# Finer-grained triangular-solve combine step, retimed solve, modulation-sum and last-head events, and the hidden-state store moved to the sync queue

A Trainium2 kernel in Tile, reviewed for correctness before it was run.

## The reference

~~~python
import jax, jax.numpy as jnp
from jax import lax
import numpy as np
D_MODEL = 1024
BATCH = 1
SEQ = 1024
DEPTH = 1
GLA_HEADS = 4
GLA_DK = D_MODEL // 2 // GLA_HEADS
GLA_DV = D_MODEL // GLA_HEADS
GLA_RANK = 16
GLA_GATE_NORM = 16.0
GDN_HEADS = 8
GDN_DK = D_MODEL // GDN_HEADS
GDN_DV = D_MODEL // GDN_HEADS
CONV_K = 4
CHUNK = 64
D_FF = 4 * D_MODEL
EPS = 1e-6
GLA_QK = GLA_HEADS * GLA_DK
GLA_V = GLA_HEADS * GLA_DV
GDN_QK = GDN_HEADS * GDN_DK
GDN_V = GDN_HEADS * GDN_DV
GDN_CONV_DIM = 2 * GDN_QK + GDN_V
IN_WIDTHS = (GLA_QK, GLA_QK, GLA_V, GLA_V, GLA_RANK,
             GDN_CONV_DIM, GDN_V, GDN_HEADS, GDN_HEADS,
             D_MODEL, D_MODEL)
IN_DIM = 2 * GLA_QK + 2 * GLA_V + GLA_RANK + GDN_CONV_DIM + GDN_V + 2 * GDN_HEADS + 2 * D_MODEL
kernel_name = 'hybrid_gla_gdn_gated_merge_block'
def rms_norm(x, w):
    xf = x.astype(jnp.float32)
    y = xf * lax.rsqrt(jnp.mean(xf * xf, axis=-1, keepdims=True) + EPS)
    return (y * w.astype(jnp.float32)).astype(x.dtype)
def l2_norm(x):
    xf = x.astype(jnp.float32)
    return (xf * lax.rsqrt(jnp.sum(xf * xf, axis=-1, keepdims=True) + EPS)).astype(x.dtype)
def causal_short_conv(x, w):
    s = x.shape[1]
    k = w.shape[0]
    xp = jnp.pad(x, ((0, 0), (k - 1, 0), (0, 0)))
    y = xp[:, 0:s] * w[0]
    for j in range(1, k):
        y = y + xp[:, j:j + s] * w[j]
    return y
def to_chunks(t):
    b, s, h = t.shape[:3]
    t = t.reshape((b, s // CHUNK, CHUNK, h) + t.shape[3:])
    return jnp.moveaxis(t, 3, 1)
def from_chunks(t):
    b, h, n, c, d = t.shape
    return jnp.transpose(t, (0, 2, 3, 1, 4)).reshape(b, n * c, h, d)
def gla_chunked(q, k, v, gk):
    out_dtype = v.dtype
    dk = q.shape[-1]
    q = to_chunks(q.astype(jnp.float32)) * (dk ** -0.5)
    k = to_chunks(k.astype(jnp.float32))
    v = to_chunks(v.astype(jnp.float32))
    b = jnp.cumsum(to_chunks(gk.astype(jnp.float32)), axis=3)
    b_last = b[:, :, :, -1:, :]
    q_dec = q * jnp.exp(b)
    k_inv = k * jnp.exp(-b)
    causal = jnp.tril(jnp.ones((CHUNK, CHUNK), dtype=bool))
    att = jnp.einsum('bhnid,bhnjd->bhnij', q_dec, k_inv)
    att = jnp.where(causal, att, 0.0)
    o_intra = jnp.einsum('bhnij,bhnjv->bhniv', att, v)
    k_state = k * jnp.exp(b_last - b)
    dec = jnp.exp(b_last[:, :, :, 0, :])
    def step(state, inp):
        qd, ks, vv, dc = inp
        o = jnp.einsum('bhcd,bhdv->bhcv', qd, state)
        state = dc[..., None] * state + jnp.einsum('bhcd,bhcv->bhdv', ks, vv)
        return state, o
    bsz, h = q.shape[0], q.shape[1]
    s0 = jnp.zeros((bsz, h, dk, v.shape[-1]), jnp.float32)
    xs = (jnp.moveaxis(q_dec, 2, 0), jnp.moveaxis(k_state, 2, 0),
          jnp.moveaxis(v, 2, 0), jnp.moveaxis(dec, 2, 0))
    _, o_inter = lax.scan(step, s0, xs)
    o = o_intra + jnp.moveaxis(o_inter, 0, 2)
    return from_chunks(o).astype(out_dtype)
def gated_delta_chunked(q, k, v, beta, g):
    out_dtype = v.dtype
    dk = q.shape[-1]
    q = to_chunks(q.astype(jnp.float32)) * (dk ** -0.5)
    k = to_chunks(k.astype(jnp.float32))
    v = to_chunks(v.astype(jnp.float32))
    beta = to_chunks(beta.astype(jnp.float32))
    gc = jnp.cumsum(to_chunks(g.astype(jnp.float32)), axis=-1)
    causal = jnp.tril(jnp.ones((CHUNK, CHUNK), dtype=bool))
    strict = jnp.tril(jnp.ones((CHUNK, CHUNK), dtype=bool), k=-1)
    diff = gc[..., :, None] - gc[..., None, :]
    decay_mat = jnp.exp(jnp.where(causal, diff, -jnp.inf))
    kb = k * beta[..., None]
    a_mat = jnp.where(strict, jnp.einsum('bhnid,bhnjd->bhnij', kb, k) * decay_mat, 0.0)
    eye = jnp.eye(CHUNK, dtype=jnp.float32)
    rhs = jnp.concatenate([v * beta[..., None], kb * jnp.exp(gc)[..., None]], axis=-1)
    sol = lax.linalg.triangular_solve(a_mat + eye, rhs, left_side=True, lower=True)
    dv = v.shape[-1]
    u = sol[..., :dv]
    w = sol[..., dv:]
    att = jnp.einsum('bhnid,bhnjd->bhnij', q, k) * decay_mat
    q_dec = q * jnp.exp(gc)[..., None]
    g_last = gc[..., -1]
    k_state = k * jnp.exp(g_last[..., None] - gc)[..., None]
    dec = jnp.exp(g_last)
    def step(state, inp):
        qd, at, uu, ww, ks, dc = inp
        v_new = uu - jnp.einsum('bhcd,bhdv->bhcv', ww, state)
        o = jnp.einsum('bhcd,bhdv->bhcv', qd, state) + jnp.einsum('bhij,bhjv->bhiv', at, v_new)
        state = dc[..., None, None] * state + jnp.einsum('bhcd,bhcv->bhdv', ks, v_new)
        return state, o
    bsz, h = q.shape[0], q.shape[1]
    s0 = jnp.zeros((bsz, h, dk, dv), jnp.float32)
    xs = tuple(jnp.moveaxis(t, 2, 0) for t in (q_dec, att, u, w, k_state, dec))
    _, o = lax.scan(step, s0, xs)
    return from_chunks(jnp.moveaxis(o, 0, 2)).astype(out_dtype)
def hybrid_layer(x, c, ada_w, ada_b, pre_mix_w, post_mix_w, pre_mlp_w, post_mlp_w,
                 w_in, gla_w_lr, gla_b_lr, gla_onorm_w, gdn_conv_w, gdn_a_log, gdn_dt_bias,
                 gdn_onorm_w, w_branch_gla, w_branch_gdn, w_out, mlp_w1, mlp_w2):
    bsz, s, d = x.shape
    mod = jax.nn.silu(c) @ ada_w + ada_b
    shift1, scale1, gate1, shift2, scale2, gate2 = [m[:, None, :] for m in jnp.split(mod, 6, axis=-1)]
    h = rms_norm(x, pre_mix_w) * (1.0 + scale1) + shift1
    proj = h @ w_in
    idx = [int(i) for i in np.cumsum(np.array(IN_WIDTHS))[:-1]]
    (a_q, a_k, a_v, a_g, a_lr, d_qkv, d_g, d_beta, d_a, m_a, m_d) = jnp.split(proj, idx, axis=-1)
    a_gk = jax.nn.log_sigmoid(a_lr @ gla_w_lr + gla_b_lr) / GLA_GATE_NORM
    o_a = gla_chunked(a_q.reshape(bsz, s, GLA_HEADS, GLA_DK),
                      a_k.reshape(bsz, s, GLA_HEADS, GLA_DK),
                      a_v.reshape(bsz, s, GLA_HEADS, GLA_DV),
                      a_gk.reshape(bsz, s, GLA_HEADS, GLA_DK))
    o_a = rms_norm(o_a, gla_onorm_w) * jax.nn.silu(a_g.reshape(bsz, s, GLA_HEADS, GLA_DV))
    y_a = o_a.reshape(bsz, s, GLA_V) @ w_branch_gla
    d_qkv = jax.nn.silu(causal_short_conv(d_qkv, gdn_conv_w))
    d_q, d_k, d_v = jnp.split(d_qkv, [GDN_QK, 2 * GDN_QK], axis=-1)
    d_q = l2_norm(d_q.reshape(bsz, s, GDN_HEADS, GDN_DK))
    d_k = l2_norm(d_k.reshape(bsz, s, GDN_HEADS, GDN_DK))
    beta = jax.nn.sigmoid(d_beta)
    g = -jnp.exp(gdn_a_log) * jax.nn.softplus(d_a + gdn_dt_bias)
    o_d = gated_delta_chunked(d_q, d_k, d_v.reshape(bsz, s, GDN_HEADS, GDN_DV), beta, g)
    o_d = rms_norm(o_d, gdn_onorm_w) * jax.nn.silu(d_g.reshape(bsz, s, GDN_HEADS, GDN_DV))
    y_d = o_d.reshape(bsz, s, GDN_V) @ w_branch_gdn
    merged = jax.nn.sigmoid(m_a) * y_a + jax.nn.sigmoid(m_d) * y_d
    x = x + gate1 * rms_norm(merged @ w_out, post_mix_w)
    h2 = rms_norm(x, pre_mlp_w) * (1.0 + scale2) + shift2
    y = jnp.square(jax.nn.relu(h2 @ mlp_w1)) @ mlp_w2
    x = x + gate2 * rms_norm(y, post_mlp_w)
    return x
def setup_inputs(seed: int = 0) -> dict:
    key = jax.random.key(seed)
    ks = jax.random.split(key, 24)
    L, D = DEPTH, D_MODEL
    f32 = jnp.float32
    def nrm(k, shape, scale):
        return jax.random.normal(k, shape, f32) * scale
    def gain(k, n):
        return 1.0 + 0.02 * jax.random.normal(k, (L, n), f32)
    dt = jnp.exp(jax.random.uniform(ks[13], (L, GDN_HEADS), f32, np.log(1e-3), np.log(1e-1)))
    return {
        'x': jax.random.normal(ks[0], (BATCH, SEQ, D), f32),
        'c': jax.random.normal(ks[1], (BATCH, D), f32),
        'ada_w': nrm(ks[2], (L, D, 6 * D), D ** -0.5),
        'ada_b': nrm(ks[3], (L, 6 * D), 0.02),
        'pre_mix_w': gain(ks[4], D),
        'post_mix_w': gain(ks[5], D),
        'pre_mlp_w': gain(ks[6], D),
        'post_mlp_w': gain(ks[7], D),
        'w_in': nrm(ks[8], (L, D, IN_DIM), D ** -0.5),
        'gla_w_lr': nrm(ks[9], (L, GLA_RANK, GLA_QK), GLA_RANK ** -0.5),
        'gla_b_lr': nrm(ks[10], (L, GLA_QK), 0.1),
        'gla_onorm_w': gain(ks[11], GLA_DV),
        'gdn_conv_w': nrm(ks[12], (L, CONV_K, GDN_CONV_DIM), CONV_K ** -0.5),
        'gdn_a_log': jnp.log(jax.random.uniform(ks[14], (L, GDN_HEADS), f32, 1.0, 16.0)),
        'gdn_dt_bias': dt + jnp.log(-jnp.expm1(-dt)),
        'gdn_onorm_w': gain(ks[15], GDN_DV),
        'w_branch_gla': nrm(ks[16], (L, GLA_V, D), GLA_V ** -0.5),
        'w_branch_gdn': nrm(ks[17], (L, GDN_V, D), GDN_V ** -0.5),
        'w_out': nrm(ks[18], (L, D, D), D ** -0.5),
        'mlp_w1': nrm(ks[19], (L, D, D_FF), D ** -0.5),
        'mlp_w2': nrm(ks[20], (L, D_FF, D), D_FF ** -0.5),
    }
def reference(x, c, ada_w, ada_b, pre_mix_w, post_mix_w, pre_mlp_w, post_mlp_w,
              w_in, gla_w_lr, gla_b_lr, gla_onorm_w, gdn_conv_w, gdn_a_log, gdn_dt_bias,
              gdn_onorm_w, w_branch_gla, w_branch_gdn, w_out, mlp_w1, mlp_w2):
    for l in range(DEPTH):
        x = hybrid_layer(x, c, ada_w[l], ada_b[l], pre_mix_w[l], post_mix_w[l], pre_mlp_w[l],
                         post_mlp_w[l], w_in[l], gla_w_lr[l], gla_b_lr[l], gla_onorm_w[l],
                         gdn_conv_w[l], gdn_a_log[l], gdn_dt_bias[l], gdn_onorm_w[l],
                         w_branch_gla[l], w_branch_gdn[l], w_out[l], mlp_w1[l], mlp_w2[l])
    return x
_drawn_inputs = setup_inputs
def setup_inputs(seed=0):
    import zlib
    import numpy as np
    out = dict(_drawn_inputs(seed))
    spreads = {}
    factors = {'pre_mix_w': 3.241,
     'post_mix_w': 4.996,
     'pre_mlp_w': 19.06,
     'post_mlp_w': 24.034,
     'gla_onorm_w': 31.208,
     'gdn_onorm_w': 32.409,
     'gla_b_lr': 3.012}
    for name, (base, spread) in spreads.items():
        noise = np.random.default_rng([zlib.crc32(name.encode()), seed]).standard_normal(out[name].shape)
        drawn = base * np.exp(spread * noise) if base else spread * noise
        out[name] = __import__('jax').numpy.asarray(drawn.astype(out[name].dtype))
    for name, factor in factors.items():
        out[name] = (out[name] * factor).astype(out[name].dtype)
    return out
~~~

## The kernel before

This version passed the check below.

Parts that the change does not touch are left out, as marked.

~~~python
from contextlib import ExitStack, nullcontext
import concourse.bass as bass
import concourse.tile as tile
from concourse import mybir
from concourse.masks import make_identity
from concourse._compat import with_exitstack
F32 = mybir.dt.float32
F32R = mybir.dt.float32r
I32 = mybir.dt.int32
U32 = mybir.dt.uint32
AF = mybir.ActivationFunctionType
ALU = mybir.AluOpType
PSUM = bass.MemoryType.PSUM
DRAM = bass.MemoryType.DRAM
D = 1024
S = 1024
NT = 8
EPS = 1e-6
C_AQ, C_AK, C_AV, C_AG, C_LR = 0, 512, 1024, 2048, 3072
C_DQ, C_DK, C_DV, C_DG, C_BETA, C_DA, C_MA, C_MD = 3088, 4112, 5136, 6160, 7184, 7192, 7200, 8224
N4, NWT, NHD, NSL = 30, 8, 4, 2
class InOrder:
# ... lines 23 to 37 left out
def block_kernel(ctx: ExitStack, tc: tile.TileContext, x, c, ada_w, ada_b, pre_mix_w, post_mix_w,
# ... lines 39 to 44 left out
    cp = ctx.enter_context(tc.tile_pool(name="cp", bufs=1))
    sm = ctx.enter_context(tc.tile_pool(name="sm", bufs=3))
    w4 = ctx.enter_context(tc.tile_pool(name="w4", bufs=1))
    rp = ctx.enter_context(tc.tile_pool(name="rp", bufs=2))
    pm = ctx.enter_context(tc.tile_pool(name="pm", bufs=2, space=PSUM))
    pa = ctx.enter_context(tc.tile_pool(name="pa", bufs=4, space=PSUM))
    dr = ctx.enter_context(tc.tile_pool(name="dr", bufs=1, space=DRAM))
    V, A, G, T = engines = [InOrder(tc, e) for e in (nc.vector, nc.scalar, nc.gpsimd, nc.tensor)]
    DMA, ST = InOrder(tc, nc.sync), nc.scalar
# ... lines 54 to 58 left out
    def t4(shape=(128, 1024), dt=F32, p="t", tag="w4"):
        return w4.tile(list(shape), dt, tag=tag, name=nm(p), bufs=tag_bufs[tag])
    def pmt():
        return pm.tile([128, 1024], F32, tag="pm", name=nm("pm"))
    def pat(shape=(128, 512)):
        return pa.tile(list(shape), F32, tag="pa", name=nm("pa"))
# ... lines 65 to 82 left out
    def small(n, p="s", bufs=3, dt=F32):
        return sm.tile([128, n], dt, tag=f"{p}{n}", name=nm(p), bufs=bufs)
# ... lines 85 to 118 left out
    ident = cp.tile([128, 128], F32, name="ident")
# ... lines 120 to 123 left out
    onesR = cp.tile([128, 128], F32R, name="onesR")
# ... lines 125 to 130 left out
    al = cp.tile([64, 1], F32, name="al")
    dtb = cp.tile([64, 1], F32, name="dtb")
# ... lines 133 to 138 left out
    quad = cp.tile([128, 4, 32], F32, name="quad")
    for a in range(0, 128, 32):
        V.tensor_copy(quad[a:a + 32], ident[a:a + 32, a:a + 32].unsqueeze(1).to_broadcast([32, 4, 32]))
    vcol = cp.tile([128, 95], F32, name="vcol")
    ccol = cp.tile([128, 96], F32, name="ccol")
    sh1 = cp.tile([128, 8], F32, name="sh1")
    am1 = cp.tile([128, 8], F32, name="am1")
    sh2 = cp.tile([128, 8], F32, name="sh2")
    am2 = cp.tile([128, 8], F32, name="am2")
    bm1 = cp.tile([128, 8], F32, name="bm1")
    def load_w(w, c0, n=256):
        raw = rp.tile([128, 8, n], F32, tag="raw", name=nm("raw"))
# ... lines 151 to 166 left out
    ssq = cp.tile([128, 8], F32, name="ssq")
    sc = cp.tile([128, 8], F32, name="sc")
    sct = cp.tile([128, 8], F32, name="sct")
# ... lines 170 to 187 left out
    def ada_pe(p):
        pac[p] = pat()
        for k in range(8):
            j = k % 4 * 32
            T.matmul(pac[p][j:j + 32, :], sc32[:, k, :], araw[(p, k // 2)][:, k % 2].rearrange("p a b -> p (a b)"),
                     start=(k < 4), stop=(k >= 4))
    def ada_out(p):
        accs[p] = t4((128, 512), p="acc")
        A.copy(accs[p], pac[p])
    def ada_fin(p):
        pcol[p] = pat()
        for i in range(4):
            T.matmul(pcol[p][:, i:i + 1], accs[p][:, i * 128:(i + 1) * 128], ones[:, 0:1], start=True, stop=True)
    def ada_cols(p):
        d = slice(2 * p, 2 * p + 2)
        V.tensor_tensor(am1[:, d], pcol[p][:, 2:4], premix[:, d], ALU.mult)
        V.tensor_tensor(am1[:, d], am1[:, d], bm1[:, d], ALU.add)
        V.tensor_tensor(sh1[:, d], pcol[p][:, 0:2], adab[:, d], ALU.add)
    hH, hL, hs = [None] * 8, [None] * 8, [None] * 8
    h_d = [dr.tile([2, 128, 1024], F32, name=f"h_d{i}") for i in range(4)]
    def high(p):
        for d in (2 * p, 2 * p + 1):
            hH[d] = t4(dt=F32R, p="hH")
            for c_ in (slice(0, 512), slice(512, 1024)) if d == 0 else (slice(0, 1024),):
                A.activation(hH[d][:, c_], xT[d][:, c_], AF.Identity, scale=am1[:, d:d + 1], bias=sh1[:, d:d + 1])
    def low(p):
        for d in (2 * p, 2 * p + 1):
            hs[d], hL[d] = t4(p="h"), t4(dt=F32R, p="hL")
            V.tensor_scalar(hs[d], xT[d], am1[:, d:d + 1], sh1[:, d:d + 1], ALU.mult, ALU.add)
            V.tensor_tensor(hL[d], hs[d], hH[d].bitcast(F32), ALU.subtract)
            ST.dma_start(h_d[d // 2][d % 2], hs[d])
            dump("hT", hs[d], lambda t, d=d: t[d * 128:(d + 1) * 128, :])
    def rhs_full(H, L):
        def get(k, hf, lo):
            t = L[k] if lo else H[k]
            return t[:, hf * 512:(hf + 1) * 512]
        return get
    h_rhs = rhs_full(hH, hL)
    def warm(ap, n):
        for _ in range(n):
            T.transpose(ap, ident, ident)
    cols, ps, ps2 = pat(), pmt(), pmt()
    banks = [ps[:, 0:512], ps[:, 512:1024], ps2[:, 0:512], ps2[:, 512:1024], pat(), pat(), pat(), None]
    for i in (0, 1):
        x_sq(i)
    x_scale(0, 2, x_root(0, 2))
    for i in (0, 1):
        x_tr(i, range(7))
    warm(cols[:, 384:512], 12)
    T.transpose(cols[:, :95], vt, ident[:95, :95])
    T.transpose(cols[:, 128:224], cvt, ident[:96, :96])
    warm(cols[:, 384:512], 4)
    for i in (2, 3):
        x_sq(i)
    x_scale(2, 2, x_root(2, 2))
    V.tensor_copy(vcol, cols[:, :95])
    V.tensor_scalar(ccol, cols[:, 128:224], 0.5, None, ALU.mult)
    V.tensor_scalar(vcol[:, 92:95], vcol[:, 92:95], 0.5, None, ALU.mult)
    ccl, adab, premix, premlp = vcol[:, 0:8], vcol[:, 8:56], vcol[:, 56:64], vcol[:, 64:72]
    blr, gon, don = vcol[:, 88:92], vcol[:, 92:94], vcol[:, 94:95]
    V.scalar_tensor_tensor(bm1, adab[:, 8:16], 1.0, premix, ALU.add, ALU.mult)
# ... lines 249 to 312 left out
    def load_raw(w, c0, n=256):
        return raws0.pop(c0, None) or load_w(w, c0, n)
    def mm3(ps_ap, wh, wl, xh, xl, first, end):
        T.matmul(ps_ap, wh, xh, start=first, stop=False)
        T.matmul(ps_ap, wh, xl, start=False, stop=False)
        last["pe"] = T.matmul(ps_ap, wl, xh, start=False, stop=end).ins
    def dense_k(ps, wH, wL, rhs, k):
        for (wt, lo) in ((wH, 0), (wH, 1), (wL, 0)):
# ... lines 321 to 344 left out
    def splits():
# ... lines 346 to 349 left out
        for e, (w, c0, n, kt, E) in enumerate(plan):
            raw = early.pop(e) if e > first else load_raw(w, c0, n)
            if e < 3:
                for i in range(2):
                    part = raw[:, :, i * 128:(i + 1) * 128]
                    yield conv_w_later(part, (128, 8, 128), *E) if e or i else conv_w_tile(part, (128, 8, 128), E=V)
            elif type(E) is tuple:
                if e + 1 < len(plan):
                    at(E[1] + 1, lambda: load(e + 1))
                yield conv_w_later(raw, (128, 8, 128), *E)
            elif kt == 4:
                yield [conv_w_tile(raw[:, 4 * i:4 * i + 4, :], (128, 4, 256), E=E) for i in range(2)]
            else:
                for i in range(n // 128):
                    yield conv_w_tile(raw[:, :, i * 128:(i + 1) * 128], (128, 8, 128), E=E)
        yield None
    ahead = [splits(), None]
    def next_w():
# ... lines 368 to 377 left out
    def dense_n(n, rhs):
        for _ in range(n):
            yield dense_b(rhs)
    def first_tiles():
        pk, pl = [pmt(), pmt()], [pat(), pat()]
# ... lines 383 to 451 left out
    ba_d = dr.tile([2, 8, 1024], F32, name="ba_d")
    gc_d = dr.tile([8, 1024], F32, name="gc_d")
    be_d = dr.tile([8, 1024], F32, name="be_d")
    ner_d = dr.tile([8, 1024], F32, name="ner_d")
    dec_d = dr.tile([64], F32, name="dec_d")
    betaC = cp.tile([128, 64], F32, name="betaC")
    rbC = cp.tile([128, 64], F32, name="rbC")
    nbrC = cp.tile([128, 64], F32, name="nbrC")
    gcN = cp.tile([128, 64], F32, name="gcN")
    ksC = cp.tile([128, 64], F32, name="ksC")
    beC = cp.tile([128, 64], F32, name="beC")
    nbrX = cp.tile([128, 32], F32, name="nbrX")
    decB = cp.tile([128, 64], F32, name="decB")
    def gates_small(sb):
# ... lines 466 to 471 left out
        dec = cp.tile([64, 1], F32, name="dec")
# ... lines 473 to 533 left out
    kT_d = [dr.tile([128, 1024], F32, name=f"kT_d{h}") for h in range(8)]
    kt_d = [dr.tile([128, 1024], F32, name=f"kt_d{h}") for h in range(8)]
    Dt_d = [dr.tile([128, 1024], F32, name=f"Dt_d{h}") for h in range(8)]
    a21_d = [dr.tile([64, 8, 64], F32, name=f"a21_d{h}") for h in range(8)]
    X_d = dr.tile([128, 64, 64], F32, name="X_d")
    U_d = dr.tile([128, 64, 64], F32, name="U_d")
# ... lines 540 to 556 left out
    ssK = cp.tile([128, 64], F32, name="ssK")
    QT = 18
# ... lines 559 to 562 left out
    def token_sums(sq, dst, dt, add=0.0):
        z = {}
        def part(hf):
# ... lines 566 to 569 left out
            V.reduce_sum(z["r"][:, hf * 16:(hf + 1) * 16], r3(z["t"][:, h_], 16), axis=mybir.AxisListType.X)
        def total():
            ps = pat()
            T.matmul(ps[:, 0:32], quad.rearrange("p a b -> p (a b)"), z["r"], start=True, stop=True)
# ... lines 574 to 577 left out
        at(dt + 1, lambda: part(1))
        at(dt + 6, total)
    Dk = {}
    def load_decay(h):
# ... lines 582 to 636 left out
    def key_norms():
# ... lines 638 to 649 left out
        V.tensor_copy(nb[0:64], ps[0:64, 0:256])
        ST.dma_start(be_d.rearrange("h (t q) -> (h t) q", q=128), nb[0:64, 0:128])
        ST.dma_start(ner_d.rearrange("h (t q) -> (h t) q", q=128), nb[0:64, 128:256])
    A_d = dr.tile([128, 32, 32], F32, name="A_d")
    B_d = dr.tile([128, 32, 32], F32, name="B_d")
    def solve():
        X = [t4((128, 32, 32), p="X") for _ in range(2)]
# ... lines 657 to 661 left out
        for e, c_ in enumerate(sides):
            with tc.issue_after(last["dma"]):
                DMA.dma_start(X[e], X_d[:, c_, c_])
        yield
        for e, c_ in enumerate(sides):
            V.tensor_mul(X[e], X[e], nb[:, c_].unsqueeze(1).to_broadcast([128, 32, 32]))
            G.affine_select(out=X[e], in_=X[e], compare_op=ALU.is_gt, fill=0.0, base=0,
                            pattern=[[-1, 32], [1, 32]], channel_multiplier=0)
        yield
        tmp = t4((128, 2, 512), p="Xt")
        for j in range(1, 31):
            n = 31 - j
            tv = [tmp[:, e, :j * n].rearrange("p (a b) -> p a b", a=j) for e in range(2)]
            for e in range(2):
                V.tensor_mul(tv[e], X[e][:, j, j + 1:].unsqueeze(1).to_broadcast([128, j, n]),
                             X[e][:, 0:j, j:j + 1].to_broadcast([128, j, n]))
            for e in range(2):
                V.tensor_add(X[e][:, 0:j, j + 1:], X[e][:, 0:j, j + 1:], tv[e])
            yield
        zero, ut, vs = [t4((128, 32, 32), p="Xs") for _ in range(3)]
        G.memset(zero, 0.0)
        for e in range(2):
            G.affine_select(out=X[e], in_=X[e], compare_op=ALU.not_equal, fill=1.0, base=0,
                            pattern=[[-1, 32], [1, 32]], channel_multiplier=0)
        yield
        A.copy(ut, X[0].rearrange("p a j -> p j a"))
        V.tensor_tensor(vs, X[1], nb[:, hi].unsqueeze(2).to_broadcast([128, 32, 32]), ALU.mult)
        for e, c_ in enumerate(sides):
            ST.dma_start(U_d[:, c_, c_], X[e])
        ST.dma_start(U_d[:, hi, lo], zero)
        yield
        ST.dma_start(A_d, ut)
        ST.dma_start(B_d, vs)
        sa, su, sv_ = [t4((128, 32, 32), p="Xs") for _ in range(3)]
        for q in range(4):
            DMA.dma_start(sa[32 * q:32 * q + 32], X_d[:, lo, hi].rearrange("(g q) j i -> q j g i", q=4)[q])
        yield
        for t, src in ((su, A_d), (sv_, B_d)):
            for q in range(4):
                DMA.dma_start(t[32 * q:32 * q + 32], src.rearrange("(g q) j a -> q j g a", q=4)[q])
        yield
        qt, r = [t4((128, 32, 32), p="Xs") for _ in range(2)]
        def mult(o, l, rhs, g0):
            ps = pat()
            for g in range(16):
                for q in range(4):
                    p_ = slice(32 * q, 32 * q + 32)
                    T.matmul(ps[p_, g * 32:g * 32 + 32], l[p_, g0 + g, :], rhs[p_, g0 + g, :], start=True, stop=True)
            A.copy(o[:, g0:g0 + 16, :], ps.rearrange("p (g a) -> p g a", g=16))
        for g0 in (0, 16):
            mult(qt, sa, su, g0)
        yield
        for g0 in (0, 16):
            mult(r, qt, sv_, g0)
        yield
        for q in range(4):
            DMA.dma_start(U_d[:, lo, hi].rearrange("(g q) a c -> q a g c", q=4)[q], r[32 * q:32 * q + 32])
        yield
    Ub = []
    oa_d = [dr.tile([2, 128, 1024], F32, name=f"oa_d{i}") for i in range(4)]
    od_d = [dr.tile([2, 128, 1024], F32, name=f"od_d{i}") for i in range(4)]
    def gdn_head(h, then=None):
        begin = clock[0]
        def on(t, fn):
            at(begin + t - clock[0], fn)
        U = Ub[h % 2]
        ud = U_d[h * 16:(h + 1) * 16].rearrange("(t e) j i -> e j t i", e=2)
        DMA.dma_start(U[0:64, :, 0:64], ud[0])
        DMA.dma_start(U[64:128, :, 64:128], ud[1])
        a21 = sm.tile([64, 8, 64], F32, tag="a21", name=nm("a21"), bufs=1)
        DMA.dma_start(a21, a21_d[h])
        uw = t4((128, 16, 64), p="uw")
        t11, yn, u22 = uw[0:64, 0:8, :], uw[:, 8:12, :], uw[0:64, 12:16, :]
        DMA.dma_start(u22, ud[1].rearrange("j (t e) i -> e j t i", e=2)[1])
        kT, Dt = t4(p="kT", tag="sl"), t4(p="Dt", tag="hd")
        DMA.dma_start(kT, kT_d[h])
        DMA.dma_start(Dt, Dt_d[h])
        def u1():
            lo, hi = slice(0, 32), slice(32, 64)
            for a_ in (lo, hi):
                for b_ in (lo, hi):
                    V.transpose(t11[b_, :, a_], U[a_, :, b_])
        halves = (slice(64, 128), slice(0, 64))
        def u2():
            py = pat()
# ... lines 747 to 796 left out
        def token_total():
            ps = pat()
            T.matmul(ps[:, 0:32], quad.rearrange("p a b -> p (a b)"), z["r"], start=True, stop=True)
            def columns():
                for i in range(4):
                    V.tensor_scalar(vq[32 * i:32 * i + 32],
                                    ps[32 * i:32 * i + 32, 0:32].rearrange("p (t c) -> p c t", c=4)[:, i], EPS, None, ALU.add)
            on(33, columns)
        ktok, eg = t4(p="kt", tag="hd"), t4(p="eg")
        DMA.dma_start(ktok, kt_d[h])
# ... lines 807 to 823 left out
        def c0(t):
# ... lines 825 to 828 left out
                T.matmul(pv[:, 0:128], ke[:, sl], c["st"], start=False, stop=True)
            rs = c["rs"] = sm.tile([128, 128], F32, tag="rs", name=nm("rs"), bufs=2)
            A.activation(rs, pv[:, 0:128], AF.Copy, scale=rbC[:, h * 8 + t:h * 8 + t + 1])
        def c1(t):
            pv = c["pv"][:, 128:256]
            T.matmul(pv, U[:, t, :], c["rs"], start=True, stop=True)
            v2 = c["vn"] = sm.tile([128, 256], F32, tag="gst", name=nm("vn"), bufs=3)
            if t < NT - 1:
                A.activation(v2[:, 0:128], pv, AF.Copy, scale=ksC[:, h * 8 + t:h * 8 + t + 1])
            A.copy(v2[:, 128:256], pv)
        def c2(t):
            sl = slice(t * 128, (t + 1) * 128)
            i, hf, st, vs, vn = t % 4, t // 4, c["st"], c["vn"][:, 0:128], c["vn"][:, 128:256]
            if t < NT - 1:
                pS = c["pv"][:, 256:384]
                T.matmul(pS, ktok[:, sl], vs, start=True, stop=True)
                sn = c["st"] = sm.tile([128, 128], F32, tag="st", name=nm("st"), bufs=3)
                if t:
                    V.scalar_tensor_tensor(sn, st, decB[:, h * 8 + t:h * 8 + t + 1], pS, ALU.mult, ALU.add)
                else:
                    A.copy(sn, pS)
            if i == 0:
                c["po"] = pat()
            po = c["po"]
            T.matmul(po[:, i * 128:(i + 1) * 128], z["att"][:, sl], vn, start=True, stop=(t == 0))
            if t:
                T.matmul(po[:, i * 128:(i + 1) * 128], qd[:, sl], st, start=False, stop=True)
            if i == 3:
                on(47 + late if hf else 35, lambda: results(hf, po))
        late, end = (7, 27) if h == 6 else (0, 0)
        f_ = end + 2 if h == 7 else end
        def results(hf, po):
            if not hf:
                c["ob"] = t4(p="ob")
            for t in range(hf * 4, hf * 4 + 4):
                A.activation(c["ob"][:, t * 128:(t + 1) * 128], po[:, t % 4 * 128:(t % 4 + 1) * 128], AF.Square,
                             accum_out=so[:, t:t + 1])
            A.copy(c["ob"][:, hf * 512:(hf + 1) * 512], po)
        def norm():
            V.tensor_scalar(so, so, 1.0 / 128, None, ALU.mult)
            V.scalar_tensor_tensor(so, vq, 128.0 * EPS, so, ALU.mult, ALU.add)
            c["rf"] = rsqrt(so, 8)
        def scale():
            V.tensor_tensor(r3(c["ob"]), r3(c["ob"]), colb(c["rf"], 8), ALU.mult)
        def fin(hf):
            pt, h_ = pat(), slice(hf * 512, (hf + 1) * 512)
            for i in range(4):
                t = hf * 4 + i
                T.transpose(pt[:, i * 128:(i + 1) * 128], c["ob"][:, t * 128:(t + 1) * 128], ident)
            on(53 + f_ + hf, lambda: V.scalar_tensor_tensor(sg[:, h_], pt, don, sg[:, h_], ALU.mult, ALU.mult))
            if hf:
                on(56 + f_, lambda: (DMA if h == 7 else A).dma_start(od_d[h // 2][h % 2], sg))
                dump("odT", sg, lambda t: t[h * 128:(h + 1) * 128, :])
        for t in range(NT):
            on(24 + 3 * t, lambda t=t: c0(t))
            on(25 + 3 * t, lambda t=t: c1(t))
            on(26 + 3 * t, lambda t=t: c2(t))
        if then:
            then()
        on(48 + end, norm)
        on(50 + end, scale)
        on(52 + f_, lambda: fin(0))
        on(53 + f_, lambda: fin(1))
        psg = dense_b(h_rhs)
        sg = t4(p="si")
# ... lines 894 to 927 left out
    def gla_head(hh):
# ... lines 929 to 1000 left out
        def state(t):
# ... lines 1002 to 1005 left out
            sn = c["st"] = sm.tile([128, 256], F32, tag="gst", name=nm("gst"), bufs=3)
# ... lines 1007 to 1043 left out
        def fin(ft, g, half):
# ... lines 1045 to 1052 left out
            if g:
                at(2, lambda: ST.dma_start(oa_d[hh][ft], sg[ft]))
                dump("oaT", sg[ft], lambda t: t[(hh * 2 + ft) * 128:(hh * 2 + ft + 1) * 128, :])
        def fin_pe(ft, g):
# ... lines 1057 to 1069 left out
    sig_d = [[dr.tile([2, 128, 1024], F32, name=f"sg_d{i}_{j}") for j in range(4)] for i in range(2)]
    def branch_gate():
        for j, ps in enumerate(dense_n(8, h_rhs)):
            s_ = t4(p="sig")
            A.activation(s_, ps, AF.Tanh, scale=0.5)
            at(4, lambda s_=s_, j=j: ST.dma_start(sig_d[0][j // 2][j % 2], s_))
            yield
    gw_d = [dr.tile([1024], F32, name=f"gw_d{i}") for i in range(2)]
    ADA = ((2048, 16, 72, None), (3072, 24, None, sh2), (4096, 32, None, am2), (5120, 40, 80, None))
# ... lines 1079 to 1088 left out
                adat[i] = t4(p="aacc", tag="hd")
                V.tensor_scalar(adat[i], raw, sc[:, k:k + 1], None, ALU.mult)
            else:
                V.scalar_tensor_tensor(adat[i], raw, sc[:, k:k + 1], adat[i], ALU.mult, ALU.add)
        if k == 7:
            at(28 if i == 3 else 8, lambda: ada_total(i))
    def ada_total(i):
        _, b0, w0, dst = ADA[i]
        acc, bias, z = adat.pop(i), adab[:, b0:b0 + 8], {}
        t, r = t4(p="sqt"), small(32, "asr", 2)
        def part(hf):
            h_ = slice(hf * 512, (hf + 1) * 512)
            with V.behind():
                V.transpose(t[:, h_], acc[:, h_])
                V.reduce_sum(r[:, hf * 16:(hf + 1) * 16], r3(t[:, h_], 16), axis=mybir.AxisListType.X)
        def total():
            z["ps"] = pat()
            T.matmul(z["ps"][:, 0:32], quad.rearrange("p a b -> p (a b)"), r, start=True, stop=True)
        def columns():
            o = small(8, "gcol", 1) if dst is None else dst
            for c in range(4):
                q = slice(32 * c, 32 * c + 32)
                V.tensor_tensor(o[q], z["ps"][q, 0:32].rearrange("p (t c) -> p c t", c=4)[:, c], bias[q], ALU.add)
            if dst is None:
                V.tensor_tensor(o, o, vcol[:, w0:w0 + 8], ALU.mult)
                at(10, lambda: ada_row(i, o))
            elif dst is am2:
                V.scalar_tensor_tensor(am2, am2, 1.0, premlp, ALU.add, ALU.mult)
        part(0)
        at(2, lambda: part(1))
        at(14 if i == 3 else 5, total)
        at(15 if i == 3 else 6, columns)
    def ada_row(i, g):
        ps, row = pat(), sm.tile([128, 256], F32, tag="gst", name=nm("grow"), bufs=3)[:, 0:128]
        T.transpose(ps[0:8, 0:128], g, ident)
        V.tensor_copy(row[0:8], ps[0:8, 0:128])
        ST.dma_start(gw_d[i // 3].rearrange("(r p) -> r p", p=128), row[0:8])
    cmask = cp.tile([128, 128], U32, name="cmask")
    def masks():
        causal = t4((128, 128), p="causal")
        G.memset(causal, 1.0)
        G.affine_select(out=causal, in_=causal, compare_op=ALU.is_ge, fill=0.0, base=0,
                        pattern=[[1, 128]], channel_multiplier=-1)
        G.tensor_copy(cmask, causal)
    sb_lba, *keys = first_tiles()
    masks()
    raws0[C_DK + 512] = load_w(w_in, C_DK + 512)
    gates_small(sb_lba)
    begin = clock[0]
    def on(t, fn):
        at(begin + t - clock[0], fn)
    on(6, lambda: raws0.__setitem__(C_DK + 768, load_w(w_in, C_DK + 768)))
    on(22, lambda: raws0.__setitem__(C_MA, load_w(w_in, C_MA)))
    z1 = {}
    on(2, lambda: z1.__setitem__("t", key_tanh(keys[1])))
    on(3, lambda: key_silu(keys[1], z1["t"]))
    key_head(0, keys[0], on, (2, 4), (3, 5), (19, 21), (21, 22), (22, 23))
    key_head(1, keys[1], on, (6, 10), (7, 11), (23, 23), (23, 23), (24, 24))
    for h, ps in enumerate(dense_n(6, h_rhs), 2):
        e_ = clock[0] - begin
        y, z_ = key_copy(h, ps), {}
        for s_ in (1, 2, 3):
            on(e_ + s_, lambda h=h, ps=ps, y=y, s_=s_: key_tap(h, ps, y, s_))
        on(e_ + 4, lambda y=y, z_=z_: z_.__setitem__("t", key_tanh(y)))
        on(e_ + 5, lambda y=y, z_=z_: key_silu(y, z_["t"]))
        ends = {2: ((27, 29), (29, 30), (30, 31)), 3: ((31, 31), (31, 31), (32, 32))}.get(
            h, ((e_ + 11, e_ + 13), (e_ + 13, e_ + 14), (e_ + 14, e_ + 15)))
        key_head(h, y, on, (e_ + 9, e_ + 13), (e_ + 10, e_ + 14), *ends)
    sv = solve()
    at(17, key_norms)
    at(29, lambda: next(sv))
    for j in range(31):
        at(37 + j, lambda: next(sv, None))
    for t in (69, 72, 76, 83, 91, 94, 97):
        at(t, lambda: next(sv, None))
    smask[0] = t4(p="smask")
    G.memset(smask[0], 1.0)
    G.memset(smask[0].rearrange("p (t q) -> p t q", q=64)[:, :, 0:1], 0.0)
    for j, _ in enumerate(branch_gate()):
        if j == 1:
            for e in strict:
                e.strict = False
        if j == 5:
            gla_gate(0)
    gatt.append(t4((128, 8, 128), p="gatt"))
    G.memset(gatt[0], 0.0)
    for n in range(32):
        at(4 + 12 * n, lambda n=n: ada_rest(n))
    for hh in range(4):
        gla_head(hh)
    for i in range(2):
        u_ = t4((128, 8, 128), p="U")
        G.memset(u_, 0.0)
        Ub.append(u_)
    for e in (T, V, A):
        e.last, e.strict = e.recent, True
    sub, add, mul = ALU.subtract, ALU.add, ALU.mult
    HALF = (slice(0, 512), slice(512, 1024))
    FULL = slice(0, 1024)
    def tt(E, o, a, b, op):
        return E.tensor_tensor(o, a, b, op)
    def pair_tile(p, tag="w4", dt=F32):
        return t4((128, 2, 512), dt, p, tag)
    def mmc(ps, w, m, start, stop, cont):
# ... lines 1193 to 1197 left out
    class Branch:
# ... lines 1199 to 1212 left out
        def load_w(self, key, ring=False):
            if ring:
                r_ = rp.tile([128, 4, 512], F32, tag="raw", name=nm("raw"))
# ... lines 1216 to 1232 left out
        def x_low(self, p, key, kp):
            H, L = self.xo[p, kp]
# ... lines 1235 to 1238 left out
        def w_low(self, p, key, h):
            H, L = self.wo[p, h]
# ... lines 1241 to 1245 left out
        def w_neg(self, p, key, h):
            H, L = self.wo[p, h]
# ... lines 1248 to 1268 left out
    ga, gd = Branch(0, w_bgla, oa_d), Branch(1, w_bgdn, od_d)
    md = Branch(1, w_in[:, C_MD:C_MD + 1024], h_d)
    def plan_ops(b, t0, rows):
        for t, name, *a in rows:
# ... lines 1273 to 1359 left out
    def m_high(tb, kp):
        H = mH[kp][tb] = pair_tile("mH", dt=F32R)
        A.copy(H, zf(tb, kp))
    def m_low(tb, kp):
        L = mL[kp][tb] = pair_tile("mL", dt=F32R)
# ... lines 1365 to 1406 left out
    def wo_load(k, ring):
        if ring:
            raw = rp.tile([128, 2, 1024], F32, tag="raw", name=nm("raw"))
# ... lines 1410 to 1418 left out
    def wo_low(k, dma=False):
        H, L = wo[k]
# ... lines 1421 to 1437 left out
    ORDER = ("P2", "P1", "P6", "P7", "P4", "P5", "P3")
# ... lines 1439 to 1449 left out
    LD = InOrder(tc, nc.sync)
    for e in (*engines, LD):
        e.strict = True
    F = [[None] * 4 for _ in range(2)]
    ops = {}
    def split_op(key, src, kps=(0, 1), tag="w4"):
        for kp in kps:
            H, L = ops[key, kp] = [pair_tile("o" + key, tag, F32R) for _ in range(2)]
# ... lines 1458 to 1495 left out
    NG = 16
    NC_ = 8
    y_d = [dr.tile([7, 128, 2, 512], F32, name=f"y_d{c}") for c in range(NC_)]
    u_d = [dr.tile([128, 512], F32, name=f"u_d{g}") for g in range(NG)]
    def prod1(ps, w, key, first):
        for k in range(4):
            H, L = ops[key, k // 2]
# ... lines 1503 to 1515 left out
    def load_pass1(g):
        if len(ring) < 2 and g % 2 == 0:
            ring.append(rp.tile([128, 2, 8, 128], F32, tag="raw", name=nm("raw")))
# ... lines 1519 to 1528 left out
    for t in range(NT):
# ... lines 1530 to 1547 left out
        for k in range(8):
            H, L = mH[k // 2][hf][:, k % 2, to:to + 128], mL[k // 2][hf][:, k % 2, to:to + 128]
# ... lines 1550 to 1555 left out
    def t_ops():
# ... lines 1557 to 1560 left out
        def low(key, src, kp):
            H, L = ops[key, kp]
            tt(V, L, src[kp], H.bitcast(F32), sub)
        def steps(key, o, a, b, tag="w4"):
            if a:
                yield lambda: tt(V, o[0], a[0], b[0], sub)
                yield lambda: (tt(V, o[1], a[1], b[1], sub), cast(key, o, 0, tag))
            else:
                yield lambda: cast(key, o, 0, tag)
            yield lambda: (low(key, o, 0), cast(key, o, 1, tag))
            yield lambda: low(key, o, 1)
        for s_ in (("B22", b22, None, None, "hd"), ("T1", b12, b12, b11), ("T2", b12, b22, b12), ("T3", b11, b12, b11),
                   ("T4", b21, b21, b12)):
            yield from steps(*s_)
    todo = []
    def some(n):
# ... lines 1577 to 1579 left out
    def load_pass2(g, parts=None):
        parts = parts or (rp.tile([128, 8, 256], F32, tag="raw", name=nm("raw")),)
# ... lines 1582 to 1645 left out
    BANK = {"P6": "b", "P5": "c", "P3": "c", "P7": "d", "P4": "d"}
# ... lines 1647 to 1698 left out
    GROUPS = ((0,), (1, 2), (3, 4), (5, 6))
    ORD = ("P1", "P2", "P5", "P3", "P6", "P7", "P4")
    SLOT = {"P1": 0, "P2": 1, "P4": 2, "P5": 3, "P6": 4, "P7": 5, "P3": 6}
    seq = [(gi, key, c) for gi, grp in enumerate(GROUPS) for key in ORD for c in grp]
    yo, wop, wb = {}, {}, {}
    def load_w2(c, top):
        if top:
            r_ = rp.tile([128, 2, 1024], F32, tag="raw", name=nm("raw"))
# ... lines 1707 to 1712 left out
    def load_y(n):
        _, key, c = seq[n]
        H, L = yo[n] = pair_tile("yH", "w4", F32R), pair_tile("yL", "w4", F32R)
        LD.dma_start(L.bitcast(F32), y_d[c][SLOT[key]])
    def high_y(n):
        H, L = yo[n]
        A.copy(H, L.bitcast(F32))
    def low_y(n):
        H, L = yo[n]
        tt(V, L, L.bitcast(F32), H.bitcast(F32), sub)
    WSRC = {"P1": "11", "P2": "21", "P5": "12", "P3": "22", "P6": "12", "P7": "11", "P4": "21"}
# ... lines 1724 to 1729 left out
    def high_w(n):
        _, key, c = seq[n]
        H, L = wop[n] = pair_tile("w2", "wt", F32R), pair_tile("w2", "wt", F32R)
        A.copy(H, wb[c, WSRC[key]])
    def low_w(n):
        _, key, c = seq[n]
        H, L = wop[n]
        tt(V, L, wb[c, WSRC[key]], H.bitcast(F32), sub)
    def stage(n, offs, fn):
        if n + offs < len(seq):
            fn(n + offs)
    def part(ps, y, w, i, first, end, cont):
        (yH, yL), (wH, wL) = y, w
        to = slice(i * 128, (i + 1) * 128)
        for f in range(2):
            mmc(ps, yH[:, f, to], wH[:, f], first and f == 0, False, cont)
            mmc(ps, yH[:, f, to], wL[:, f], False, False, cont)
            mmc(ps, yL[:, f, to], wH[:, f], False, end and f == 1, cont)
        tick()
    LOADY = 4
# ... lines 1750 to 1800 left out
    def last_ops():
        c = NC_ - 1
        def yb(s0):
            H, L = yo["e", s0] = pair_tile("yH", "w4", F32R), pair_tile("yL", "w4", F32R)
# ... lines 1805 to 1809 left out
        def wh(key, tag):
            H, L = wop["e", key] = pair_tile("w2", tag, F32R), pair_tile("w2", tag, F32R)
            A.copy(H, wb[c, key])
        def wl(key):
            H, L = wop["e", key]
# ... lines 1815 to 1832 left out
    for n in range(len(seq)):
        gi, key, c = seq[n]
        grp = GROUPS[gi]
        first, end = c == grp[0], c == grp[-1]
        for dt, fn in due.get(n, ()):
            at(dt, fn)
# ... lines 1839 to 1844 left out
        for i in range(4):
# ... lines 1846 to 1848 left out
            else:
# ... lines 1850 to 1852 left out
                start, cont = first and key in ("P2", "P5", "P6"), key not in ("P2", "P5", "P6")
            part(ps, yo[n], wop[n], i, start, end, cont)
            if end and key != "P1":
                at(1, lambda gi=gi, key=key, i=i, ps=ps: read(gi, key, i, ps))
            if end and key == "P1" and gi == len(GROUPS) - 1:
                at(6 + 3 * i, lambda i=i: read1(i))
        yo.pop(n)
        wop.pop(n)
    fin = {}
    def finish(t, ps):
        ya, jk, yg, v2, end = yacc[t], t4(p="jk"), t4(p="yg"), small(3, "fv"), t == NT - 1
        rows = slice(t * 128, (t + 1) * 128)
        if end:
            xr = t4(p="xr")
            LD.dma_start(xr, out[rows, :])
        parts = ENDS if end else [FULL]
        for i, c_ in enumerate(parts):
            tt(V, ya[:, c_], ps[i] if end else ps, ya[:, c_], add)
            A.activation(jk[:, c_], ya[:, c_], AF.Square, accum_out=v2[:, i:i + 1])
            tt(V, yg[:, c_], ya[:, c_], gw2[0][:, c_], mul)
            if i == 1:
                V.tensor_add(v2[:, 0:1], v2[:, 0:1], v2[:, 1:2])
        v = v2[:, 0:1]
        if end:
            V.tensor_add(v, v, v2[:, 2:3])
        V.tensor_scalar(v, v, 1.0 / D, EPS, ALU.mult, ALU.add)
        r = rsqrt(v, 1)
        if not end:
            A.activation(yg, yg, AF.Copy, scale=r)
            G.dma_start(out[rows, :], yg, accum_op=add)
            return
        for i, c_ in enumerate(HALF):
            V.scalar_tensor_tensor(xr[:, c_], yg[:, c_], r, xr[:, c_], ALU.mult, ALU.add)
            (ST if i else LD).dma_start(out[rows, c_], xr[:, c_])
    ENDS = (HALF[0], slice(512, 768), slice(768, 1024))
    YS = {(0, 0): 0, (0, 1): 1, (1, 0): 3, (1, 1): 2}
    flush()
    for t in range(NT):
        hf, to = t // 4, slice(t % 4 * 128, t % 4 * 128 + 128)
        end = t == NT - 1
        ps = [pat() for _ in ENDS] if end else pmt()
        for i, cs in enumerate(ENDS if end else (None,)):
            for a_ in range(2):
                H, L = yo["e", YS[hf, a_]]
                for f in range(2):
                    for (lh, w_) in ((H, 0), (H, 1), (L, 0)):
                        for cf in ((cs.start // 512,) if end else (0, 1)):
                            w = wop["e", f"{a_ + 1}{cf + 1}"][w_]
                            o_, w = (ps[i], w[:, f, cs.start % 512:(cs.stop - 1) % 512 + 1]) if end else (ps[:, HALF[cf]], w[:, f])
                            T.matmul(o_[:, :cs.stop - cs.start] if end else o_, lh[:, f, to], w,
                                     start=(a_ == 0 and f == 0 and w_ == 0 and lh is H), stop=(a_ == 1 and f == 1 and lh is L))
        if end:
            ps = [p[:, :c_.stop - c_.start] for p, c_ in zip(ps, ENDS)]
        finish(t, ps)
_INS = ['x', 'c', 'ada_w', 'ada_b', 'pre_mix_w', 'post_mix_w', 'pre_mlp_w', 'post_mlp_w', 'w_in', 'gla_w_lr',
        'gla_b_lr', 'gla_onorm_w', 'gdn_conv_w', 'gdn_a_log', 'gdn_dt_bias', 'gdn_onorm_w', 'w_branch_gla',
        'w_branch_gdn', 'w_out', 'mlp_w1', 'mlp_w2']
_OUTS = [((1, 1024, 1024), 'float32')]
def kernel(**inputs):
# ... lines 1912 to 1918 left out
    for name in _INS:
        a = _np.ascontiguousarray(inputs[name])
        arrays[f"in_{name}_dram"] = a
        args.append(nc.dram_tensor(f"in_{name}_dram", a.shape, _mybir.dt.from_np(a.dtype), kind="ExternalInput").ap())
    for i, (shape, dtype) in enumerate(_OUTS):
        dt = _mybir.dt.from_np(_np.dtype(dtype))
        args.append(nc.dram_tensor(f"out_{i}_dram", shape, dt, kind="ExternalOutput").ap())
# ... lines 1926 to 1930 left out
~~~

## The change

The change smooths engine load around the blocked triangular solve. The two batched 32x32 products that build the off-diagonal block now run as sixteen small pieces, one per tick, with the solve's earlier steps pulled forward to make room. The store of the modulated hidden state moves from the scalar queue to the ordered sync queue, which relieves ScalarE. The reduction matmul for the remaining modulation vectors and the final transposes of the last delta-rule head move to later ticks, away from other PE work.

~~~diff
--- before.py
+++ after.py
@@ -214,9 +214,9 @@
         for d in (2 * p, 2 * p + 1):
             hs[d], hL[d] = t4(p="h"), t4(dt=F32R, p="hL")
             V.tensor_scalar(hs[d], xT[d], am1[:, d:d + 1], sh1[:, d:d + 1], ALU.mult, ALU.add)
             V.tensor_tensor(hL[d], hs[d], hH[d].bitcast(F32), ALU.subtract)
-            ST.dma_start(h_d[d // 2][d % 2], hs[d])
+            DMA.dma_start(h_d[d // 2][d % 2], hs[d])
             dump("hT", hs[d], lambda t, d=d: t[d * 128:(d + 1) * 128, :])
     def rhs_full(H, L):
         def get(k, hf, lo):
             t = L[k] if lo else H[k]
@@ -699,22 +699,23 @@
         for t, src in ((su, A_d), (sv_, B_d)):
             for q in range(4):
                 DMA.dma_start(t[32 * q:32 * q + 32], src.rearrange("(g q) j a -> q j g a", q=4)[q])
         yield
-        qt, r = [t4((128, 32, 32), p="Xs") for _ in range(2)]
         def mult(o, l, rhs, g0):
             ps = pat()
-            for g in range(16):
+            for g in range(4):
                 for q in range(4):
                     p_ = slice(32 * q, 32 * q + 32)
                     T.matmul(ps[p_, g * 32:g * 32 + 32], l[p_, g0 + g, :], rhs[p_, g0 + g, :], start=True, stop=True)
-            A.copy(o[:, g0:g0 + 16, :], ps.rearrange("p (g a) -> p g a", g=16))
-        for g0 in (0, 16):
+            A.copy(o[:, g0:g0 + 4, :], ps[:, 0:128].rearrange("p (g a) -> p g a", g=4))
+        qt = t4((128, 32, 32), p="Xs")
+        for g0 in range(0, 32, 4):
             mult(qt, sa, su, g0)
-        yield
-        for g0 in (0, 16):
+            yield
+        r = t4((128, 32, 32), p="Xs")
+        for g0 in range(0, 32, 4):
             mult(r, qt, sv_, g0)
-        yield
+            yield
         for q in range(4):
             DMA.dma_start(U_d[:, lo, hi].rearrange("(g q) a c -> q a g c", q=4)[q], r[32 * q:32 * q + 32])
         yield
     Ub = []
@@ -855,9 +856,9 @@
                 T.matmul(po[:, i * 128:(i + 1) * 128], qd[:, sl], st, start=False, stop=True)
             if i == 3:
                 on(47 + late if hf else 35, lambda: results(hf, po))
         late, end = (7, 27) if h == 6 else (0, 0)
-        f_ = end + 2 if h == 7 else end
+        f_ = end + 6 if h == 7 else end
         def results(hf, po):
             if not hf:
                 c["ob"] = t4(p="ob")
             for t in range(hf * 4, hf * 4 + 4):
@@ -1115,10 +1116,10 @@
             elif dst is am2:
                 V.scalar_tensor_tensor(am2, am2, 1.0, premlp, ALU.add, ALU.mult)
         part(0)
         at(2, lambda: part(1))
-        at(14 if i == 3 else 5, total)
-        at(15 if i == 3 else 6, columns)
+        at(14, total)
+        at(15, columns)
     def ada_row(i, g):
         ps, row = pat(), sm.tile([128, 256], F32, tag="gst", name=nm("grow"), bufs=3)[:, 0:128]
         T.transpose(ps[0:8, 0:128], g, ident)
         V.tensor_copy(row[0:8], ps[0:8, 0:128])
@@ -1158,9 +1159,9 @@
     at(17, key_norms)
     at(29, lambda: next(sv))
     for j in range(31):
         at(37 + j, lambda: next(sv, None))
-    for t in (69, 72, 76, 83, 91, 94, 97):
+    for t in (69, 70, 72, 78, *range(85, 93), *range(93, 101), 101):
         at(t, lambda: next(sv, None))
     smask[0] = t4(p="smask")
     G.memset(smask[0], 1.0)
     G.memset(smask[0].rearrange("p (t q) -> p t q", q=64)[:, :, 0:1], 0.0)
~~~

## The check

The check is the build for the chip, then a run in the instruction-level simulator with its race detector on. The run must end, and the outputs must be finite and agree with the reference within bounds. The ways it can end:

A. it passes
B. a data race: two accesses to the same memory (SBUF, PSUM or DRAM) that nothing orders, a PSUM bank conflict among them
C. a semaphore race: a wait that different increments can meet, or an increment or clear that is not ordered with a wait and can change what the wait sees
D. deadlock or hang: instructions wait on each other for ever, whether the build finds the cycle, the simulator stops, or the run times out
E. NaN or inf turns up in an output or on the way
F. wrong values: finite, but they differ from the reference by more than the check allows
G. a read of memory that was never written or still holds another tile's data, or an access out of bounds
H. the build refuses the kernel: no space, an operand or instruction that the hardware rules do not allow, or a check of the builder such as low-precision accumulation
I. the chip stops the program with an error

## The review, before the run

**Generator count.** This is the first thing that could silently break.
- In the visible code, `solve()` reaches its 32nd yield after the X load, the masking step and the 30 elimination steps. The calls at 29 and at 37..67 make exactly 32.
- The old tail had 7 yields and 7 calls.
- The new tail yields once each for the `zero` setup, the `ut`/`vs` step, the `sa` load and the `su`/`sv_` load. It then yields 8 times for `qt`, 8 for `r` and once for the final store, which is 21.
- The new call list is 4 + 8 + 8 + 1 = 21. The last call, at 101, issues the `U_d[:, lo, hi]` store, so no step is dropped.

**Order against consumers.** `U_d` is read in `gdn_head`, which needs `Ub`, built after four `gla_head` calls. The key-tile offsets suggest about 8 ticks per dense block. Tick 101 would then fall inside the first GLA head, well before any `U` load. The DRAM round trips through `A_d`, `B_d` and `X_d` keep their code order, and Tile tracks them.

**Indices.** `for g in range(4)` writes columns 0..127 of the bank, and `ps[:, 0:128]` is all that is read. `o[:, g0:g0 + 4, :]` with `range(0, 32, 4)` covers all 32 groups. `r` slice g0 needs only `qt` slice g0, written 8 ticks earlier. No unwritten PSUM column is read.

**PSUM accumulation.** Every product is a single `start=True, stop=True` matmul. Clearing written-bits for the bank and quadrant leaves earlier data intact, as the Trainium skill's PSUM page states. The four `q` products still target distinct quadrants. This is unchanged.

**PSUM slots.** `pa` has 4 banks. Each `mult` takes one and frees it with the `A.copy` next in code, so one free bank per tick at 85..100 is enough. The old code already needed one at 91 and 94. The GLA bodies are hidden, so the other ticks cannot be checked directly.

**SBUF slots.** `w4` has 30 slots. `hH` and `hL` hold 16, and `smask` and `gatt` hold 2, which leaves at most 12.
- Solve tiles live before: three during 83..91, four at 91, then only `r` after 94.
- Solve tiles live now: three from 78, four (`sa`, `su`, `sv_`, `qt`) during 85..92, three (`sv_`, `qt`, `r`) during 93..100.
- The peak is unchanged but lasts longer, beside GLA head 0's own tiles. Exhaustion under ordered engines could become a build-time deadlock. Strict ordering is relaxed from `j == 1` of the branch gate, which helps.
- This is the least trusted place.

**`h_d` store.** `DMA` is ordered, so the store can sit behind the loads traced before it on that queue, keeping `hs[d]` alive longer. At d=7 the main tiles are 8 `hH`, 8 `hL`, 8 `hs` and 1 `xT`, which is 25 of 30 even if no `hs` was released. A cycle looks unlikely. Readers of `h_d` come much later through the `md` branch.

**Head 7.** `f_` goes from 2 to 6, so `fin` runs at 58 and 59 and the `od_d` store at 62. Head 6 stores at 83 on its own clock. If heads are 24 ticks apart, as the chain offsets suggest, that is tick 59 on head 7's clock. Consumers already had to wait for 59, so the new demand is about three ticks. A branch load of `od_d[3]` traced at 60..61 would read unwritten DRAM, but that schedule is hidden. PSUM pressure drops, because the old 54/55 transposes met head 6's at 55/56.

**`ada_total`.** `r` has two buffers, and consecutive vectors are 96 ticks apart. `total` still precedes `columns`, and `ada_row` is chained from `columns`. `sh2` and `am2` are needed only in the MLP phase.

**Numerics and races.** The same products run with the same operands. Tile generates the semaphores for every moved instruction. The edits look like consistent retiming.

Chances: A 69%, B 3%, C 1%, D 15%, E 5%, F 3%, G 2%, H 2%, I 0%.

Forecast: A

## The result

The version passed the check. It also gave the right result on a Trainium2 chip.

## An earlier try

An earlier version of this change produced NaN or inf:

~~~text
NonfiniteError: U_d_474 has 4096 nan elements, 25%
~~~

From that version to this one:

~~~diff
--- before.py
+++ after.py
@@ -694,30 +694,33 @@
         ST.dma_start(B_d, vs)
         sa, su, sv_ = [t4((128, 32, 32), p="Xs") for _ in range(3)]
         for q in range(4):
             DMA.dma_start(sa[32 * q:32 * q + 32], X_d[:, lo, hi].rearrange("(g q) j i -> q j g i", q=4)[q])
         yield
         for t, src in ((su, A_d), (sv_, B_d)):
             for q in range(4):
                 DMA.dma_start(t[32 * q:32 * q + 32], src.rearrange("(g q) j a -> q j g a", q=4)[q])
         yield
-        qt, r = [t4((128, 32, 32), p="Xs") for _ in range(2)]
         def mult(o, l, rhs, g0):
             ps = pat()
             for g in range(4):
                 for q in range(4):
                     p_ = slice(32 * q, 32 * q + 32)
                     T.matmul(ps[p_, g * 32:g * 32 + 32], l[p_, g0 + g, :], rhs[p_, g0 + g, :], start=True, stop=True)
             A.copy(o[:, g0:g0 + 4, :], ps[:, 0:128].rearrange("p (g a) -> p g a", g=4))
-        for o, l, rhs in ((qt, sa, su), (r, qt, sv_)):
-            for g0 in range(0, 32, 4):
-                mult(o, l, rhs, g0)
-                yield
+        qt = t4((128, 32, 32), p="Xs")
+        for g0 in range(0, 32, 4):
+            mult(qt, sa, su, g0)
+            yield
+        r = t4((128, 32, 32), p="Xs")
+        for g0 in range(0, 32, 4):
+            mult(r, qt, sv_, g0)
+            yield
         for q in range(4):
             DMA.dma_start(U_d[:, lo, hi].rearrange("(g q) a c -> q a g c", q=4)[q], r[32 * q:32 * q + 32])
         yield
     Ub = []
     oa_d = [dr.tile([2, 128, 1024], F32, name=f"oa_d{i}") for i in range(4)]
     od_d = [dr.tile([2, 128, 1024], F32, name=f"od_d{i}") for i in range(4)]
     def gdn_head(h, then=None):
         begin = clock[0]
         def on(t, fn):
@@ -1151,19 +1154,19 @@
         on(e_ + 5, lambda y=y, z_=z_: key_silu(y, z_["t"]))
         ends = {2: ((27, 29), (29, 30), (30, 31)), 3: ((31, 31), (31, 31), (32, 32))}.get(
             h, ((e_ + 11, e_ + 13), (e_ + 13, e_ + 14), (e_ + 14, e_ + 15)))
         key_head(h, y, on, (e_ + 9, e_ + 13), (e_ + 10, e_ + 14), *ends)
     sv = solve()
     at(17, key_norms)
     at(29, lambda: next(sv))
     for j in range(31):
         at(37 + j, lambda: next(sv, None))
-    for t in (69, 72, 76, *range(83, 91), *range(91, 99), 101):
+    for t in (69, 70, 72, 78, *range(85, 93), *range(93, 101), 101):
         at(t, lambda: next(sv, None))
     smask[0] = t4(p="smask")
     G.memset(smask[0], 1.0)
     G.memset(smask[0].rearrange("p (t q) -> p t q", q=64)[:, :, 0:1], 0.0)
     for j, _ in enumerate(branch_gate()):
         if j == 1:
             for e in strict:
                 e.strict = False
         if j == 5:
~~~

## Which parts matter

Each of these was run through the same check:

- the change without its part at lines 218 to 218 (from `ST.dma_start(h_d[d // 2][d % 2], hs[d])`) of the kernel before: passed the check
- the change without its part at lines 703 to 706 (from `qt, r = [t4((128, 32, 32), p="Xs") for _ in range(2)]`) of the kernel before: was refused by the build ("IndexError: index 32 for dimension 1 is out of range [0, 32) for [128, 32, 32]. Note bass does not support negative indexing. /   line 296, in run_due: fn() /   line 1165, in <lambda>: at(t, lambda: next(sv, None))")

## Why

**The tick calls match the generator's yields.** Each `next(sv, None)` runs one stretch of `solve()` up to its next `yield`. The visible stretches are the `X` load, the mask step and 30 elimination trips, which is 32. The call at 29 and the calls at 37..67 are also 32. The new tail has 4 set-up stretches, 8 for `qt`, 8 for `r` and one that issues the `U_d[:, lo, hi]` store, which is 21. The list `(69, 70, 72, 78, *range(85, 93), *range(93, 101), 101)` has 4 + 8 + 8 + 1 = 21 entries. Lines 657 to 661 are left out, but a yield there would have left the old kernel's 39 calls one short of its last store, and that kernel passed.

**The earlier try decides this point.** Its generator also had 21 tail stretches, but its list `(69, 72, 76, *range(83, 91), *range(91, 99), 101)` has only 20 entries. Counted out, 83 loads `su` and `sv_`, 84 to 91 make `qt`, 92 to 98 make seven pieces of `r`, and 101 makes the eighth. The stretch with the final store is never reached. `next(sv, None)` gives no sign of a generator left unfinished, so the program built and ran.

The report fits this. 4096 at 25% means 16384 elements, the size of the `u22` view: four blocks of 64×64. One 32×32 quadrant of four blocks is 4096. The other three quadrants are stored earlier from `X[e]` and `zero`, so the missing one is `lo, hi`. The working version adds one entry.

**Piece size and stride agree.** `for g in range(4)` goes with `range(0, 32, 4)` and with `ps[:, 0:128]`. The run without lines 703 to 706 kept the old `range(16)` under the new stride. At g0 = 20, g = 12 the index is 32, and the build stopped with "index 32 for dimension 1 is out of range [0, 32)".

**The second product reads finished data.** `mult(r, qt, sv_, g0)` reads only `qt` groups g0 to g0+3, which `A.copy(o[:, g0:g0 + 4, :], ...)` wrote eight calls earlier. All products are `start=True, stop=True` and use disjoint columns or quadrants, so no partial sum can be lost.

**`U_d` is written before it is read.** Tile orders the loads in `gdn_head` after the store because the store is traced first, at tick 101. A last call traced after the first head's loads would have the same effect as a missing one. That variant was not run.

**The `h_d` store may use either queue.** The version that keeps `ST.dma_start` there passed too, so the move to `DMA` is not needed for correctness.

**Reduction sums.** `part(1)` runs at 2, `total` at 14 and `columns` at 15, and the case `i == 3` already used 14 and 15. `r` comes from two buffers, and the vectors are at least 96 ticks apart if `ada_rest`, whose head is left out, takes the eight `k` of one vector in turn.

**What is not settled.** The later `t4` call for `r` came together with the new list, so its own effect was not run. By the count, the missing call explains the NaN without it. Leaving out the `f_` change or the reduction retiming was also not run. How many `w4` and `pa` slots were free is not shown, only that the build found no deadlock.

## On a chip

The version also gave the right result on a Trainium2 chip, so the simulator's verdict on values is confirmed by that run. Whether the finer pieces and later ticks save time on the chip is not shown, and nothing printed above measures it.

## The review in hindsight

The review was right, and the deciding step is its first: "The new call list is 4 + 8 + 8 + 1 = 21." The same count applied to the earlier try gives 20, and it names the dropped `U_d[:, lo, hi]` store without a run. The review also saw that a shortage would be silent.

One small flaw remains. It took the count of 32 from "the visible code" and did not close the left-out lines of `solve()`. The old kernel's pass with exactly 39 calls would have closed them. Naming the SBUF slots as the least trusted place was fair, since the free slots are not shown, though the failures shown lay elsewhere: in the number of calls, and in the pairing of inner range with outer stride.

The index check, "covers all 32 groups", matches the run in which the old inner range met the new stride and ran past the end. The worries about slots and about the `h_d` store were worked through and came to nothing. The run without the queue move passed as well.

## What to carry to other kernels

When a generator is advanced by a fixed list of scheduled calls, count the yields against the calls whenever a loop inside it is split. With `next(g, None)`, one call too few drops the last step without any error from the call itself, and here that step was the store. When a batch is cut into smaller pieces, change the inner count, the outer stride and the slice that is copied out together. A predecessor that passed with an exact count also tells whether left-out lines can hold an extra yield, if a lost last step would have failed its check.
